# A change to a kernel

A Trainium2 kernel in raw Bass. Each change is traced through the code before it is run; then its result is given, and at the end why.

## The inputs

From the reference program:

~~~python
D_MODEL = 1024
BATCH = 1
SEQ = 512
DEPTH = 1
N_META = 16
GRID_W = 64
Q_BLOCK = 128
ROPE_THETA = 10000.0
MLA_HEADS = 4
Q_LORA = 256
KV_LORA = 128
NOPE_DIM = 128
ROPE_DIM = 64
V_DIM = 128
QK_DIM = NOPE_DIM + ROPE_DIM
GQA_HEADS = 4
GQA_KV_HEADS = 2
GQA_DIM = 128
AXIAL_HALF = GQA_DIM // 2
MLA_WIDTH = MLA_HEADS * V_DIM
GQA_WIDTH = GQA_HEADS * GQA_DIM
MIX_WIDTH = MLA_WIDTH + GQA_WIDTH
IN_SPLITS = (Q_LORA, KV_LORA, ROPE_DIM, GQA_HEADS * GQA_DIM, GQA_KV_HEADS * GQA_DIM, GQA_KV_HEADS * GQA_DIM)
IN_COLS = sum(IN_SPLITS)
IN_OFFSETS = tuple(int(o) for o in np.cumsum(IN_SPLITS)[:-1])
N_EXPERTS = 32
TOP_K = 4
D_FF = D_MODEL
SWIGLU_LIMIT = 7.0
SWIGLU_ALPHA = 1.702
RMS_EPS = 1e-6
LN_EPS = 1e-5
DEEPNORM_ALPHA = (2.0 * DEPTH) ** 0.25
DEEPNORM_BETA = (8.0 * DEPTH) ** -0.25
CHUNK = 64
N_PREV_CHUNKS = 8
BAND = (N_PREV_CHUNKS + 1) * CHUNK
HEAD_DIM = 64
H_A = 8
H_B = 4
V_DIM_B = 2 * HEAD_DIM
W_A = H_A * HEAD_DIM
QK_B = H_B * 2 * HEAD_DIM
REL_CLIP = 128
def setup_inputs(seed=0):
    out = dict(first_inputs(seed))
    for name, value in second_inputs(seed + 1).items():
        if name != "x":
            out[name + "_2"] = value
    return out
def setup_inputs(seed=0):
    import zlib
    import numpy as np
    out = dict(_drawn_inputs(seed))
    spreads = {}
    factors = {'b_router': 3.862,
     'b_gate_up': 8.0,
     'b_down': 5.836,
     'b_gate_2': 6.491,
     'rel_bias_2': 3.876,
     'lambda_q1_2': 8.0,
     'lambda_k1_2': 8.0,
     'lambda_q2_2': 64.0,
     'lambda_k2_2': 51.616,
     'subln_g_2': 5.459,
     'ln1_b_2': 2.712,
     'ln2_b_2': 2.797}
    for name, (base, spread) in spreads.items():
        noise = np.random.default_rng([zlib.crc32(name.encode()), seed]).standard_normal(out[name].shape)
        drawn = base * np.exp(spread * noise) if base else spread * noise
        out[name] = __import__('jax').numpy.asarray(drawn.astype(out[name].dtype))
    for name, factor in factors.items():
        out[name] = (out[name] * factor).astype(out[name].dtype)
    return out
~~~

## The kernel

This version passes the check below. Parts that the changes do not touch are left out, as marked.

~~~python
import math
from contextlib import ExitStack
import concourse.bass as bass
from concourse import mybir
F32 = mybir.dt.float32
I32 = mybir.dt.int32
U32 = mybir.dt.uint32
F32R = mybir.dt.float32r
ALU = mybir.AluOpType
ACT = mybir.ActivationFunctionType
AX = mybir.AxisListType
P = 128
D = 1024
KD = D // P
S = 512
NT = S // P
META = 16
L = S + META
LH = L // 2
QLORA, KVLORA, ROPE, NOPE, VDIM = 256, 128, 64, 128, 128
HM = 4
HG, HKV = 4, 2
ZQA, ZKVA, ZKPE, ZQG, ZKG, ZVG = 0, 256, 384, 448, 960, 1216
ZCOLS = 1472
# ... lines 25 to 31 left out
OVER = ITEMS + 1 - LAST
# ... lines 33 to 36 left out
BW = 2048
CH = 12
CS = 6
# ... lines 40 to 47 left out
DH = 64
# ... lines 49 to 108 left out
def build(nc, A, out):
    ctx = ExitStack()
    with ctx:
        def sb(name, shape, dt=F32):
# ... lines 113 to 122 left out
        PS = ctx.enter_context(nc.psum_tensor("PS", [P, 8, 512], F32))
        ring_at = -(-nc.sbuf_base // 32) * 32
        ring = sb("ring", [P, 2 * CS * BW])
        act_at = -(-nc.sbuf_base // 32) * 32
        act = sb("act", [P, 26624])
        ring_parts = nc.alloc_sbuf_tensor_at("ring_parts", [P, 2 * CS * BW], F32R, offset=ring_at)
# ... lines 129 to 142 left out
        xs = sb("xs", [P, 720])
# ... lines 144 to 146 left out
        def v(at, *shape, parts=P, of=act):
            n = 1
            for x in shape:
                n *= x
            a = of[0:parts, at:at + n]
            if len(shape) == 2:
                a = a.rearrange("p (a b) -> p a b", a=shape[0])
            if len(shape) == 3:
                a = a.rearrange("p (a b c) -> p a b c", a=shape[0], b=shape[1])
            return a
        def part(at, *shape, parts=P):
            return v(at, *shape, parts=parts, of=act_parts)
        HN = v(0, 5, D)
        HT = v(5120, KD, L)
        qnT = v(5120, HM, S)
        knT = v(7168, HM, L)
        qaT = v(9344, 2, S)
        kvaT = v(10368, L)
        kpe, kpe_all = v(10896, L, parts=ROPE), v(10896, L)
        qgT = v(11424, HG, S)
        kgT = v(13472, HKV, L)
        V = v(14528, 5, HM * VDIM)
        Vg = v(17088, 5, HKV * VDIM)
        qrT, qrT_all = v(18368, HM, S, parts=ROPE), v(18368, HM, S)
        Pb = v(20416, 2, L)
        PTb = v(21472, 2, 5 * P)
        sqb = v(20416, 2, 1024)
        cosM, sinM = v(22752, L, parts=ROPE), v(23280, L, parts=ROPE)
# ... lines 175 to 186 stand in the diff
        wkvb = ring[:, 22016:23040]
        w_o_s = ring[:, 12288:20480].rearrange("p (k c) -> p k c", k=KD)
        w_o_lo = ring_parts[:, 12288:20480].rearrange("p (k c) -> p k c", k=KD)
        w_o_hi = [part(at, D) for at in (5120, 6144, 7168, 8192, 14528, 15552, 18368, 19392)]
        H1 = ring[:, 20480:24576].rearrange("p (t d) -> p t d", t=NT)
        O = H1
        ln1G, ln1B = v(20480, D), v(21504, D)
# ... lines 194 to 298 left out
        def count_high(i, c, last=False):
# ... lines 300 to 308 left out
        def past(name, value):
            on, base = BASE.get(name, (name, 0))
            return sem[on], base + value
        def signal(name, by=1):
            given[name] = given.get(name, 0) + by
            return sem[BASE.get(name, (name, 0))[0]]
        def latest(name):
            return past(name, given[name])
        def put(name, b):
            on = signal(name)
            where[name, given[name]] = b
            return on
        def bank_of(name, n):
            return PS[:, where[name, n], :]
        @block.tensor
        def _(eng):
            cur, free = [0], {b: past("ident_in", 16) for b in range(8)}
            def next_bank(of=8):
                b = cur[0] % of
                cur[0] = (b + 1) % 8
                return b
            def mm(o, lhsT, rhs, first=True, last=True, **kw):
                return eng.matmul(o, lhsT, rhs, start=first, stop=last, **kw)
# ... lines 332 to 340 left out
            for t in range(NT):
                eng.wait_ge(*(past("ln0_out", t + 2) if t < NT - 1 else past("ln0_last", 1)))
                for k in range(KD):
                    if t == 0:
                        column.append(next_bank())
                        eng.wait_ge(*free[column[k]])
                        free[column[k]] = past(("hT_act", "hT_dve")[k % 2], k // 2 + 1)
                    ins = eng.transpose(PS[:, column[k], t * P:(t + 1) * P], HN[:, t, k * P:(k + 1) * P], ident)
                    if t == NT - 1:
                        ins.then_inc(put("hT_psum", column[k]), 1)
            def turned_feature(k):
                eng.wait_ge(*past(("hT_act", "hT_dve")[k % 2], k // 2 + 1))
            def turn_meta():
                eng.wait_ge(*past("ln0_out", 1))
                b = next_bank()
                eng.wait_ge(*free[b])
                free[b] = past("hT_dve", 5)
                for k in range(KD):
                    ins = eng.transpose(PS[:, b, k * META:(k + 1) * META], HN[0:META, 4, k * P:(k + 1) * P],
                                        ident[0:META, 0:META])
                ins.then_inc(put("hT_psum", b), 1)
            zb = [(ZQA, P, 0, S), (ZQA + P, P, 0, S), (ZKVA, P, 0, LH), (ZKVA, P, LH, L),
                  (ZKPE, ROPE, 0, LH), (ZKPE, ROPE, LH, L)]
            zb += [(ZQG + h * P, P, 0, S) for h in range(HG)]
# ... lines 365 to 371 stand in the diff
                for k in range(KD):
                    if n == 0:
# ... lines 374 to 381 stand in the diff
                free[b] = past("rms_std", j + 1)
                for m in range(2 if j == 0 else 1):
                    ins = mm(PS[:, b, 0:w], ones, sqb[:, j % 2, m * S:m * S + w], m == 0, m == (j == 0))
                ins.then_inc(put("ss_psum", b), 1)
# ... lines 386 to 391 stand in the diff
                    m, src, w = permG[0:ROPE, 0:ROPE], qrT[:, n - 2, :], S
                b = next_bank()
# ... lines 394 to 410 stand in the diff
                n = P if t < NT else META
# ... lines 412 to 423 stand in the diff
                b = next_bank()
                eng.wait_ge(*free[b])
                free[b] = past("qr_raw", h + 1)
                for k in range(2):
                    ins = mm(PS[0:ROPE, b, :], wqb[:, k, h * QK + NOPE:(h + 1) * QK], qaT[:, k, :], k == 0, k == 1)
                ins.then_inc(put("qr_psum", b), 1)
            for h in range(HM):
                b = next_bank()
                eng.wait_ge(*free[b])
                free[b] = past("qn_out", h + 1)
                for k in range(2):
                    ins = mm(PS[:, b, :], wqb[:, k, h * QK:h * QK + NOPE], qaT[:, k, :], k == 0, k == 1)
# ... lines 436 to 439 left out
            for h in range(HM):
                for a in range(2):
                    b = next_bank()
                    eng.wait_ge(*free[b])
                    free[b] = past("kn_out", 2 * h + a + 1)
                    ins = mm(PS[:, b, 0:LH], wkvb[:, h * 256:h * 256 + NOPE], kvaT[:, a * LH:(a + 1) * LH])
                    ins.then_inc(put("kn_psum", b), 1)
            wv = wkvb.rearrange("p (h c) -> p h c", h=HM)[:, :, NOPE:]
            for t in range(5):
                n = P if t < NT else META
                b = next_bank()
                eng.wait_ge(*free[b])
                free[b] = past("v_out", t + 1)
                mm(PS[0:n, b, :].rearrange("p (h c) -> p h c", h=HM), kvaT[:, t * P:t * P + n], wv).then_inc(
# ... lines 454 to 459 stand in the diff
                    eng.wait_ge(*past("rope_done", 3 + h))
                cur[0] += cur[0] % 2
                cur[0] %= 8
                for a in range(2):
                    b = next_bank()
                    eng.wait_ge(*free[b])
                    free[b] = past("prob", u + 1)
                    keys = slice(a * LH, (a + 1) * LH)
                    if h < HM:
                        mm(PS[:, b, 0:LH], qnT[:, h, t * P:(t + 1) * P], knT[:, h, keys], True, False)
                        ins = mm(PS[:, b, 0:LH], qrT_all[:, h, t * P:(t + 1) * P], kpe_all[:, keys], False, True)
                    else:
                        ins = mm(PS[:, b, 0:LH], qgT[:, h - HM, t * P:(t + 1) * P], kgT[:, (h - HM) // 2, keys])
                ins.then_inc(put("s_psum", b), 1)
            def turn_probs(u):
                eng.wait_ge(*past("prob", u + 1))
                b0 = next_bank()
                eng.wait_ge(*free[b0])
                free[b0] = past("pT_out", 2 * u + 1)
                b1 = next_bank()
# ... lines 480 to 483 left out
                eng.transpose(PS[0:META, b1, 0:P], Pb[:, u % 2, 4 * P:L], ident).then_inc(put("pT_psum", b1), 1)
            def attend(u):
                h = u // NT
                if u == 0:
                    eng.wait_ge(*past("zero_rows", 6))
# ... lines 489 to 503 left out
            for u in range(U + 2):
                if u == HM * NT:
                    eng.wait_ge(*past("rope_done", 14))
# ... lines 507 to 530 left out
            def project(g, t):
                eng.wait_ge(*past("oT_out", NT * g + t + 1))
                rows = slice(t * P, (t + 1) * P)
# ... lines 534 to 612 left out
            def prefixes():
# ... lines 614 to 616 left out
                mm(PS[0:E, 5, 64:65], triu[0:E, 0:E], xc).then_inc(put("prefix_psum", 5), 1)
# ... lines 618 to 884 left out
            def scores_a(q):
# ... lines 886 to 890 left out
                for e in range(2):
                    rows = slice(DH * e, DH * (e + 1))
# ... lines 893 to 1039 left out
            for f in range(4):
                hidden_block(f, held[f], w, slice(S // 2, S)).then_inc(put("ff_psum", held[f]), 1)
            for half in range(2):
# ... lines 1043 to 1048 left out
                first = cur[0]
# ... lines 1050 to 1075 left out
        def _(eng):
            def chunk_src(e, c):
                gu = A["w_gate_up"][0][bass.ds(e, 1)].rearrange("o (p k) c -> (o p) k c", k=KD)
                dn = A["w_down"][0][bass.ds(e, 1)].rearrange("o (h m j) d -> (o m) h j d", h=2, m=P)
                if c < 8:
                    h, kp = c // 4, c % 4
                    return gu[:, 2 * kp:2 * kp + 2, h * D:(h + 1) * D]
# ... lines 1083 to 1089 left out
            w_in_v = A["w_in"][0].rearrange("(k p) c -> p k c", p=P)
            for n, (a, b) in enumerate(((0, ZQG), (ZQG, ZKG), (ZKG, ZCOLS))):
                eng.dma_start(w_in_s[:, :, a:b], w_in_v[:, :, a:b]).then_inc(signal(f"w_in{n}", 16), 16)
                if n == 0:
                    eng.dma_start(cm[:, 1:, :], A["c_mats"][:, 1:, :]).then_inc(signal("mats_in", 16), 16)
            eng.dma_start(lnG, A["ln_emb_g"].rearrange("(o d) -> o d", o=1).to_broadcast([P, D])).then_inc(
                signal("ln0_gb", 16), 16)
            eng.dma_start(lnB, A["ln_emb_b"].rearrange("(o d) -> o d", o=1).to_broadcast([P, D])).then_inc(
                signal("ln0_gb", 16), 16)
# ... lines 1099 to 1113 stand in the diff
            eng.dma_start(chunk_place(3), chunk_src(0, 3)).then_inc(sem["expert_in3"], 16)
            eng.wait_ge(*past("o_ready", 32))
            eng.dma_start(ln1G, A["ln1_g"].to_broadcast([P, D])).then_inc(signal("ln1_gb", 16), 16)
            eng.dma_start(ln1B, A["ln1_b"].to_broadcast([P, D])).then_inc(signal("ln1_gb", 16), 16)
            for m, name in enumerate(("q1", "k1", "q2", "k2")):
                eng.dma_start(lamv[:, m, :], A[f"lambda_{name}_2"].to_broadcast([P, DH])).then_inc(
# ... lines 1120 to 1178 left out
            for n, (kind, c) in enumerate(plan_block2()):
                if n < 2:
                    eng.wait_ge(sem["gate_up_used"], final * 8 + (2 * n + 2))
                if n == 2:
# ... lines 1183 to 1186 left out
                    eng.dma_start(ln2G, A["ln2_g"].to_broadcast([P, D])).then_inc(signal("ln2_gb", 16), 16)
                    eng.dma_start(ln2B, A["ln2_b"].to_broadcast([P, D])).then_inc(signal("ln2_gb", 16), 16)
# ... lines 1189 to 1199 left out
                if n == 14:
                    eng.wait_ge(*past("branch1_psum", KD))
                    eng.dma_start(ln3G, A["ln1_g_2"].to_broadcast([P, D])).then_inc(signal("ln3_gb", 16), 16)
                    eng.dma_start(ln3B, A["ln1_b_2"].to_broadcast([P, D])).then_inc(signal("ln3_gb", 16), 16)
# ... lines 1204 to 1210 left out
                if n == 16:
                    eng.dma_start(ln4G, A["ln2_g_2"].to_broadcast([P, D])).then_inc(signal("ln4_gb", 16), 16)
                    eng.dma_start(ln4B, A["ln2_b_2"].to_broadcast([P, D])).then_inc(signal("ln4_gb", 16), 16)
        @block.scalar
        def _(eng):
# ... lines 1216 to 1228 left out
            def centre(n):
                t = EMBED_ORDER[n]
                rows = P if t < NT else META
                eng.wait_ge(*past("ln0_scale", n + 1))
                A_(HN[0:rows, t, :], HN[0:rows, t, :], ACT.Identity, scale=rst[0:rows, t:t + 1],
                   bias=small[0:rows, 24 + t:25 + t]).then_inc(signal("ln0_out"), 1)
            for n, t in enumerate(EMBED_ORDER):
                rows = P if t < NT else META
                eng.wait_ge(*past("ln0_var", n + 1))
                A_(std[0:rows, t:t + 1], mv[0:rows, t, 1:2], ACT.Sqrt, bias=EPS_LN[0:rows, :]).then_inc(
# ... lines 1239 to 1242 left out
            for k in range(0, KD, 2):
                eng.wait_ge(*past("hT_psum", k + 1))
                A_(HT[:, k, 0:S], bank_of("hT_psum", k + 1), ACT.Identity, scale=embc[:, k:k + 1],
                   bias=embc[:, KD + k:KD + k + 1]).then_inc(signal("hT_act"), 1)
            def raw(n):
                eng.wait_ge(*past("z_psum", n + 1))
                b = bank_of("z_psum", n + 1)
                if n < 2:
                    A_(qaT[:, n, :], b, ACT.Copy).then_inc(signal("z_raw"), 1)
                elif n < 4:
                    A_(kvaT[:, (n - 2) * LH:(n - 1) * LH], b[:, 0:LH], ACT.Copy).then_inc(signal("z_raw"), 1)
                elif n < 6:
                    A_(kpe[:, (n - 4) * LH:(n - 3) * LH], b[0:ROPE, 0:LH], ACT.Copy).then_inc(signal("z_raw"), 1)
                elif n < 10:
                    A_(qgT[:, n - 6, :], b, ACT.Copy).then_inc(signal("z_raw"), 1)
                else:
                    j = n - 10
                    A_(kgT[:, j // 2, j % 2 * LH:(j % 2 + 1) * LH], b[:, 0:LH], ACT.Copy).then_inc(signal("z_raw"), 1)
            def rms_std(j):
                w, dim = (S, QLORA) if j == 0 else (LH, KVLORA) if j < 3 else (S, P) if j < 7 else (LH, P)
                eng.wait_ge(*past("ss_psum", j + 1))
                b = bank_of("ss_psum", j + 1)
# ... lines 1265 to 1290 stand in the diff
                A_(V[0:n, t, :], bank_of("v_psum", t + 1)[0:n, :], ACT.Copy).then_inc(signal("v_out"), 1)
            def probs(u):
                eng.wait_ge(*past("max", u + 1))
                if u >= 2:
                    eng.wait_ge(*past("pT_psum", u - 1))
                b = where["s_psum", u + 1]
                sc = (QK if u // NT < HM else P) ** -0.5
                A_(Pb[:, u % 2, :].rearrange("p (a k) -> p a k", a=2), PS[:, b - 1:b + 1, 0:LH], ACT.Exp,
                          bias=small[:, u % 2:u % 2 + 1], scale=sc, accum_out=small[:, 4 + u % 4:5 + u % 4]).then_inc(
                              signal("prob"), 1)
            def out_heads(u):
# ... lines 1302 to 1305 left out
                A_(O[:, t, h * P:(h + 1) * P], b[:, 0:P], ACT.Copy, scale=small[:, 8 + u % 4:9 + u % 4]).then_inc(
                    signal("o_out"), 1)
            def square_heads(g, t):
                eng.wait_ge(*past("o_out", 16 * (g + 1)))
                A_(v(16576, 512), O[:, t, g * 512:(g + 1) * 512], ACT.Square,
# ... lines 1311 to 1315 left out
            def turned_heads(g, t):
                n = NT * g + t + 1
                eng.wait_ge(*past("oT_psum", n))
                A_(oThi[:, 4 * g:4 * g + 4, t * P:(t + 1) * P], four(bank_of("oT_psum", n)), ACT.Copy).then_inc(
                    signal("oT_hi"), 1)
            def w_o_high(k):
                A_(w_o_hi[k], w_o_s[:, k, :], ACT.Copy, scale=gq[:, 5 + k:6 + k]).then_inc(signal("wo_high"), 1)
            U = (HM + HG) * NT
            for u in range(U + 2):
# ... lines 1325 to 1328 left out
                if u == 17:
                    eng.wait_ge(*past("wo_in", 16))
# ... lines 1331 to 1346 left out
            A_(C2, maskb, ACT.Sin, scale=0.5).then_inc(signal("sines"), 1)
            def chunk_high(i, c, first=False, last=False):
# ... lines 1349 to 1357 left out
                A_(W1hi[c % CS], W1[c], ACT.Copy).then_inc(sem["high"], 1)
            def turned_tile(t):
                eng.wait_ge(*past("h1T_psum", 2 * t + 1))
                A_(H1T[:, 0:4, t * P:(t + 1) * P], four(bank_of("h1T_psum", 2 * t + 1)), ACT.Copy).then_inc(
# ... lines 1362 to 1382 left out
            for t in range(NT):
                eng.wait_ge(*past("tile_routed", 3 * t + 3))
                A_(listing[:, TOPK * t:TOPK * (t + 1), 0:E], OH[:, TOPK * t:TOPK * (t + 1), :], ACT.Copy,
                   scale=TOKID1[:, t:t + 1]).then_inc(signal("token_hot"), 1)
            eng.wait_ge(*past("bias_one", 1))
            for hh in range(2):
                cols = slice(hh * D, (hh + 1) * D)
                A_(bias2[0:2 * E, cols], bgu[:, cols], ACT.Copy).then_inc(signal("bias_hi"), 1)
            chunk_high(0, 3, first=True)
            for hf in range(2):
                eng.wait_ge(*past("rows_psum", hf + 1))
                A_(xg[:, hf * 512:(hf + 1) * 512], bank_of("rows_psum", hf + 1), ACT.Copy).then_inc(
                    signal("rows_out"), 1)
            def rows_high(n):
                eng.wait_ge(sem["rows_turned"], n + 1)
                A_(xThi.rearrange("p k s -> p (k s)"), PS[:, 6:8, :].rearrange("p a b -> p (a b)"),
                   ACT.Copy).then_inc(sem["xT_high"], 1)
            eng.wait_ge(*past("count_psum", 1))
            A_(cntc, bank_of("count_psum", 1)[0:E, 0:1], ACT.Copy).then_inc(signal("count_out"), 1)
# ... lines 1402 to 1404 left out
            def sigmoid(i, hh, again=True):
# ... lines 1406 to 1409 left out
                A_(sg[:, hh, :].rearrange("s (b m) -> s b m", b=2), gate_up[:, :, :, 0], ACT.Sigmoid,
                   scale=1.702).then_inc(sem[f"sig_done{hh}"], 1)
            def act_high(i, hh):
                eng.wait_ge(sem[f"act_turned{hh}"], i)
                A_(aThi[:, hh, :], PS[:, 6 + hh, :], ACT.Copy).then_inc(sem[f"aT_high{hh}"], 1)
            def take_product(i):
                eng.wait_ge(sem["down_used"], 4 * i)
                eng.wait_ge(sem["added"], 16 * i - 16)
                A_(yb, PS[:, 4:6, :].rearrange("p a b -> p (a b)"), ACT.Copy,
                   scale=slot_gate[:, bass.ds(i - 2, 1)]).then_inc(sem["down_free"], 1)
# ... lines 1420 to 1438 left out
            A_(prefix, bank_of("prefix_psum", 1)[:, 0:E + 1], ACT.Copy).then_inc(signal("prefix_out"), 1)
            A_(prec, bank_of("prefix_psum", 1)[0:E, 64:65], ACT.Copy).then_inc(signal("prefix_out"), 1)
# ... lines 1441 to 1443 left out
            A_(bd3, bd, ACT.Copy).then_inc(signal("bd_high"), 1)
            eng.wait_ge(*past("gated", 1))
            for m in (0, 2):
                A_(Gf3[:, :, m * E:(m + 1) * E], Gf, ACT.Copy).then_inc(signal("gates_high"), 1)
# ... lines 1448 to 1512 left out
            def keep(name, f):
                eng.wait_ge(*past(f"{name}_psum", f + 1))
                A_(kept[name][:, f, :], bank_of(f"{name}_psum", f + 1), ACT.Copy,
                   scale=DH ** -0.5 if name == "qa2" else 1.0).then_inc(signal(f"{name}_out"), 1)
# ... lines 1517 to 1520 left out
            for n in range(2):
                eng.wait_ge(*past("y_psum", n + 1))
                A_(yhi[:, n * 512:(n + 1) * 512], PS[:, 4 + n, :], ACT.Copy,
                   scale=slot_gate[:, bass.ds(final, 1)]).then_inc(signal("y_hi"), 1)
# ... lines 1525 to 1547 left out
            def out_a(q):
# ... lines 1549 to 1554 left out
                for e in range(2):
                    h, c = 2 * pair + e, 8 + 2 * (q % 2) + e
                    A_(XN[:, t, h * DH:(h + 1) * DH], bank_of("oa_psum", 2 * q + 1)[:, e * DH:(e + 1) * DH], ACT.Copy,
                       scale=small[:, c:c + 1]).then_inc(signal("oa_out"), 1)
            def partner_rows2(m):
# ... lines 1560 to 1567 left out
                for at in (0, DH):
                    for a, b in ((0, 8), (8, 0)):
                        eng.dma_start(sinb[at + b:at + b + 8], x[at + a:at + a + 8]).then_inc(
# ... lines 1571 to 1594 left out
            def square_b(u):
# ... lines 1596 to 1598 left out
                A_(hank[:, 0:P], b[:, 0:P], ACT.Square, accum_out=small[:, 48 + 4 * t + h:49 + 4 * t + h]).then_inc(
                    signal("act_step"), 1)
                eng.wait_ge(*latest("act_step"))
                A_(XN[:, t, 512 + h * P:512 + (h + 1) * P], b[:, 0:P], ACT.Copy).then_inc(signal("ob_raw"), 1)
            def heads_high(g):
                for t in range(NT):
                    eng.wait_ge(*past("o2T_psum", NT * g + t + 1))
                    A_(o2hi[g][:, :, o2_rows(t, g)], four(bank_of("o2T_psum", NT * g + t + 1)), ACT.Copy,
                       scale=subg if g else 1.0).then_inc(signal("o2T_hi"), 1)
            UB = HB * NT
            for u in range(UB + 2):
# ... lines 1610 to 1620 left out
                if u < UB and u % 2:
                    eng.wait_ge(*past("gate0_psum", u // 2 + 1))
                    A_(G2[:, u // 2, :], bank_of("gate0_psum", u // 2 + 1), ACT.Copy).then_inc(signal("gate0_raw"), 1)
            A_(small[:, 48:64], small[:, 48:64], ACT.Sqrt, scale=1.0 / P, bias=EPS_2).then_inc(signal("ob_std"), 1)
# ... lines 1625 to 1638 left out
            for f in range(KD):
                eng.wait_ge(*past("merged", f + 1))
                A_(mhi[:, f, :], M2[:, f, :], ACT.Copy).then_inc(signal("m_hi"), 1)
# ... lines 1642 to 1649 left out
            for half in range(2):
                for n in range(16):
# ... lines 1652 to 1654 left out
                    A_(hhi[:, n, :], hid[:, n, :], ACT.Copy).then_inc(signal("ff_hi"), 1)
# ... lines 1656 to 1668 left out
        def _(eng):
# ... lines 1670 to 1676 left out
            def normalise(X, G, n_ln, t):
# ... lines 1678 to 1682 left out
                ts(x, x, mv[0:n, t, 0:1], rst[0:n, t:t + 1], ALU.subtract, ALU.mult).then_inc(signal("dve_step"), 1)
# ... lines 1684 to 1686 left out
            def affine(X, G, B, n_ln, t, pieces=1, to=None):
# ... lines 1688 to 1694 left out
                for x, g in zip(parts_, gains):
                    stt(x, x, mv[0:n, t, 0:1], g, ALU.subtract, ALU.mult).then_inc(signal("dve_step"), 1)
# ... lines 1697 to 1705 left out
            def centring(n):
                t = EMBED_ORDER[n]
                rows = P if t < NT else META
                eng.wait_ge(*past("ln0_std", n + 1))
                eng.reciprocal(rst[0:rows, t:t + 1], std[0:rows, t:t + 1]).then_inc(signal("dve_step"), 1)
                eng.wait_ge(*latest("dve_step"))
                if n == 4:
                    ts(HN[:, t, :], HN[:, t, :], mv[:, t, 0:1], rst[:, t:t + 1], ALU.subtract, ALU.mult).then_inc(
                        signal("ln0_last"), 1)
                    return
                stt(small[0:rows, 24 + t:25 + t], mv[0:rows, t, 0:1], -1.0, rst[0:rows, t:t + 1], ALU.mult,
                    ALU.mult).then_inc(signal("ln0_scale"), 1)
            for n, t in enumerate(EMBED_ORDER):
# ... lines 1719 to 1721 left out
                    centring(n - 1)
            centring(4)
            def across(x):
                return x.rearrange("p (k o) -> p k o", o=1).to_broadcast([P, KD, META])
            eng.wait_ge(*past("embed_in", 16))
            for k in range(1, KD, 2):
# ... lines 1728 to 1733 stand in the diff
            eng.wait_ge(*latest("dve_step"))
            tt(HT[:, :, S:L], HT[:, :, S:L], across(embc[:, KD:2 * KD]), ALU.add).then_inc(signal("hT_dve"), 1)
            def job(j):
                if j == 0:
                    return [qaT[:, 0, :], qaT[:, 1, :]], [gq[:, 0:1], gq[:, 1:2]], 2
                if j < 3:
                    return [kvaT[:, (j - 1) * LH:j * LH]], [gq[:, 2:3]], 2 + j
                if j < 7:
# ... lines 1742 to 1757 stand in the diff
                eng.wait_ge(*past("gains_in", 16))
                eng.wait_ge(*past("rms_std", j + 1))
                eng.reciprocal(rb[:, j % 2, 0:w], rb[:, j % 2, 0:w]).then_inc(signal("dve_step"), 1)
                eng.wait_ge(*latest("dve_step"))
                for m, (x, g) in enumerate(zip(xs, gs)):
                    ins = stt(x, x, g, rb[:, j % 2, 0:w], ALU.mult, ALU.mult)
                    if m == len(xs) - 1:
                        ins.then_inc(signal("normed"), 1)
            def rope_sine(n):
                if n < 6:
                    eng.wait_ge(*past("rope_psum", n + 1))
                    b = bank_of("rope_psum", n + 1)
# ... lines 1770 to 1776 stand in the diff
                    o, x, s_ = rb[:, n % 2, 0:S], qg_partner[:, n - 6, :], sinG[:, 0:S]
                else:
                    a = n % 2 * LH
                    o, x, s_ = rb[:, n % 2, 0:LH], kg_partner[:, (n - 10) // 2, a:a + LH], sinG[:, a:a + LH]
# ... lines 1781 to 1795 stand in the diff
            for n in range(2 * HM):
                eng.wait_ge(*past("kn_psum", n + 1))
                eng.tensor_copy(knT[:, n // 2, n % 2 * LH:(n % 2 + 1) * LH], bank_of("kn_psum", n + 1)[:, 0:LH]).then_inc(
                    signal("kn_out"), 1)
            def row_max(u):
                eng.wait_ge(*past("s_psum", u + 1))
# ... lines 1802 to 1805 left out
                eng.tensor_reduce(small[:, 2 + u % 2:3 + u % 2], PS[:, b - 1:b + 1, 0:LH], AX.XY, ALU.max).then_inc(
# ... lines 1807 to 1810 left out
            eng.wait_ge(*past("zero_rows", 6))
# ... lines 1812 to 1822 left out
            def take_heads(g, t):
                n, rows = NT * g + t + 1, slice(t * P, (t + 1) * P)
                eng.wait_ge(*past("oT_hi", n))
                tt(oTlo[g][:, :, rows], four(bank_of("oT_psum", n)), oThi[:, 4 * g:4 * g + 4, rows].bitcast(F32),
                   ALU.subtract).then_inc(signal("oT_out"), 1)
            def w_o_low(k):
                eng.wait_ge(*past("wo_high", k + 1))
                stt(w_o_lo[:, k, :], w_o_s[:, k, :], gq[:, 5 + k:6 + k], w_o_hi[k].bitcast(F32), ALU.mult,
                    ALU.subtract).then_inc(signal("wo_low"), 1)
# ... lines 1832 to 1857 left out
            def chunk_low(i, c, last=False):
                eng.wait_ge(sem["high"], count_high(i, c, last))
                tt(W1lo[c], W1[c], W1hi[c % CS].bitcast(F32), ALU.subtract).then_inc(sem["low"], 1)
# ... lines 1861 to 1890 left out
            eng.wait_ge(*past("h0_scaled", NT))
# ... lines 1892 to 1942 left out
            def rows_low(n):
                eng.wait_ge(sem["xT_high"], n + 1)
                tt(xTlo.rearrange("p k s -> p (k s)"), PS[:, 6:8, :].rearrange("p a b -> p (a b)"),
                   xThi.rearrange("p k s -> p (k s)").bitcast(F32), ALU.subtract).then_inc(sem["xT_low"], 1)
# ... lines 1947 to 1975 left out
            def name_over():
                eng.wait_ge(*past("extra_psum", 1))
                of = bank_of("extra_psum", 1)
# ... lines 1979 to 1984 left out
            def add_over(t):
                of = bank_of("over_psum", t + 1)[:, 0:2 * OVER]
# ... lines 1987 to 2116 left out
            for t in range(NT):
                eng.wait_ge(*past(f"sum{t}_in", 16))
                for n in range(2):
                    x = XN[:, t, n * 512:(n + 1) * 512]
                    at = (3 * n + t if t < 3 else 6 + n) + 1
# ... lines 2122 to 2209 left out
            def heads_low(g, tiles=range(NT)):
                for t in tiles:
                    rows = o2_rows(t, g)
                    eng.wait_ge(*past("o2T_hi", NT * g + t + 1))
                    stt(o2lo[g][:, :, rows], four(bank_of("o2T_psum", NT * g + t + 1)), subg if g else 1.0,
                        o2hi[g][:, :, rows].bitcast(F32), ALU.mult, ALU.subtract).then_inc(signal("o2T_lo"), 1)
# ... lines 2216 to 2244 left out
            for f in range(KD):
                eng.wait_ge(*past("m_hi", f + 1))
                tt(mlo[:, f, :], M2[:, f, :], mhi[:, f, :].bitcast(F32), ALU.subtract).then_inc(signal("m_lo"), 1)
# ... lines 2248 to 2265 left out
            for half in range(2):
                for n in range(16):
# ... lines 2268 to 2270 left out
                    tt(hlo[:, n, :], hid[:, n, :], hhi[:, n, :].bitcast(F32), ALU.subtract).then_inc(signal("ff_lo"), 1)
# ... lines 2272 to 2288 left out
        @block.gpsimd
        def _(eng):
            tt, ts = eng.tensor_tensor, eng.tensor_scalar
            def shift(X, B, n_ln, nt):
                eng.wait_ge(*past(f"ln{n_ln}_gb", 32))
                for t in range(nt):
# ... lines 2295 to 2301 stand in the diff
                ts(row, row, ALPHA, None, ALU.mult).then_inc(signal("rows_scaled"), 1)
            eng.wait_ge(*past("hT_psum", 9))
            eng.wait_ge(*past("rows_scaled", 2))
            for t in range(NT + 1):
                if t < NT:
                    tt(HN[:, t, :], HN[:, t, :], lnG, ALU.mult).then_inc(signal("h0_grown"), 1)
                if t:
                    eng.wait_ge(*past("h0_grown", t))
                    tt(HN[:, t - 1, :], HN[:, t - 1, :], lnB, ALU.add).then_inc(signal("h0_scaled"), 1)
# ... lines 2311 to 2316 stand in the diff
                if n < 2:
                    eng.wait_ge(*past("z_raw", 6))
                    x, c = kpe[:, n * LH:(n + 1) * LH], cosM[:, n * LH:(n + 1) * LH]
                elif n < 6:
                    eng.wait_ge(*past("qr_raw", n - 1))
                    x, c = qrT[:, n - 2, :], cosM[:, 0:S]
# ... lines 2323 to 2325 left out
                else:
                    eng.wait_ge(*past("normed", n - 2))
                    a = n % 2 * LH
                    x, c = kgT[:, (n - 10) // 2, a:a + LH], cosG[:, a:a + LH]
                pn, w = x.shape[0], x.shape[1]
                if n:
                    eng.wait_ge(*latest("rope_done"))
# ... lines 2333 to 2339 stand in the diff
            eng.dma_start(hank.bitcast(I32), A["positions_2"].to_broadcast([P, S])).then_inc(signal("pos_in", 16), 16)
            eng.wait_ge(*past("pos_in", 16))
            eng.tensor_copy(maskb, hank.bitcast(I32)).then_inc(signal("pool_step"), 1)
            eng.wait_ge(*latest("pool_step"))
            ts(C2, maskb, INV, None, ALU.mult).then_inc(signal("pool_step"), 1)
# ... lines 2345 to 2347 left out
            ts(S2, S2, ROUND, None, ALU.subtract).then_inc(signal("pool_step"), 1)
            eng.wait_ge(*latest("pool_step"))
            for part in TWO_PI_PARTS:
                ts(maskb, S2, -part, None, ALU.mult).then_inc(signal("pool_step"), 1)
# ... lines 2352 to 2406 left out
            def count_past():
# ... lines 2408 to 2415 left out
                ts(first_item[:, LAST:E], first_item[:, LAST:E], last_at, -1.0, ALU.subtract, ALU.add).then_inc(
# ... lines 2417 to 2449 left out
            def over_table(t):
                if t > 1:
                    eng.wait_ge(*past("over_psum", t - 1))
                hot, tok = over_hot[t % 2], over_tok[t % 2]
# ... lines 2454 to 2464 left out
            tt(Gf3[:, :, E:2 * E], Gf, Gf3[:, :, 0:E].bitcast(F32), ALU.subtract).then_inc(signal("gates_split"), 1)
            eng.wait_ge(*past("bd_high", 1))
            tt(bd3[0:E, :], bd[0:E, :], bd3[0:E, :].bitcast(F32), ALU.subtract).then_inc(signal("bd_low"), 1)
# ... lines 2468 to 2554 left out
def constants():
# ... lines 2556 to 2562 left out
    part = i.copy()
    rot = i % 64 < 16
    part[rot] = (i[rot] // 64) * 64 + (i[rot] % 64 + 8) % 16
# ... lines 2566 to 2607 left out
    A = {name: nc.dram_tensor(name, a.shape, mybir.dt.from_np(a.dtype), kind="ExternalInput").ap()
         for name, a in arrays.items()}
# ... lines 2610 to 2613 left out
~~~

## The check

Each version is built for the chip and then run in the instruction-level simulator with its race detector on. The run must end, and the outputs must be finite and agree with the reference within bounds. A version can fail by a data race, a semaphore race, a deadlock, NaN or inf, wrong values, a read of memory that it has not written, or a refusal by the build. The simulator fills memory that was never written with NaN and refuses most reads of bytes that still belong to an earlier tile. The race detector takes semaphore waits and drains, with what follows from them, as order. Queue order serves between TensorE's matmuls and transposes, except in the row-tile case below; on another engine it does not order a compute instruction's write after an earlier compute instruction's read, whatever the distance. It also counts as data races, when nothing orders them, two engines on one PSUM bank and 32-partition quadrant, reads included; two matmuls from different row tiles of one tiling mode into one bank and quadrant; and two Pool instructions in which different Q7 cores both read or both write the same 16 partitions, the cores being counted from each operand's start partition. A wait on an engine's compute instruction covers its earlier compute instructions. Most reads of SBUF or PSUM bytes last written under another tensor's name are refused, padding included.

## Change 1, to the kernel above

~~~diff
--- before.py
+++ after.py
@@ -175,12 +175,22 @@
         cosG, sinG = v(23808, L), v(24336, L)
         rb = v(24864, 2, L)
         t1b = v(25920, L)
-        kpe_sin = v(4096, 2, LH, parts=ROPE)
-        lnG, lnB = v(14528, D), v(15552, D)
+        kpe_sin = [v(4624, LH, parts=ROPE), v(11776, LH, parts=ROPE, of=ring)]
+        lnG, lnB = v(22752, D), v(23776, D)
         gqa_rows, partner_rows = v(11424, HG * S + HKV * L), ring[:, 8192:8192 + HG * S + HKV * L]
         qg_partner = partner_rows[:, 0:HG * S].rearrange("p (h s) -> p h s", h=HG)
         kg_partner = partner_rows[:, HG * S:].rearrange("p (h s) -> p h s", h=HKV)
         w_in_s = ring[:, 0:KD * ZCOLS].rearrange("p (k c) -> p k c", k=KD)
+        w_in_lo = ring_parts[:, 0:KD * ZCOLS].rearrange("p (k c) -> p k c", k=KD)
+        W_IN_PLACES = ((ZKVA, ZQG, 23040), (ZQG, ZKG, 12288), (ZKG, ZVG, 16384), (ZVG, ZCOLS, 18432))
+        W_IN_SPLIT = ((ZKVA, ZQG),) + tuple((ZQG + h * P, ZQG + (h + 1) * P) for h in range(HG)) + (
+            (ZKG, ZVG), (ZVG, ZCOLS))
+        def w_in_hi(a, b):
+            first, last, at = next(x for x in W_IN_PLACES if x[0] <= a < x[1])
+            w = last - first
+            return ring_parts[:, at:at + KD * w].rearrange("p (k c) -> p k c", k=KD)[:, :, a - first:b - first]
+        x_hi = [part(at, L) for at in (14528, 15056, 15584, 16112, 18368, 18896, 19424, 4096)]
+        x_lo = part(5120, KD, L)
         oThi = ring_parts[:, 8192:8192 + KD * S].rearrange("p (k s) -> p k s", k=KD)
         oTlo = [part(9216, 4, S), part(22528, 4, S)]
         wqb = ring[:, 20480:22016].rearrange("p (k c) -> p k c", k=2)
@@ -365,7 +375,7 @@
             zb += [(ZKG + j * P, P, a, a + LH) for j in range(HKV) for a in (0, LH)]
             def z_block(n):
                 c, w, a, b_ = zb[n]
-                eng.wait_ge(*past(f"w_in{0 if c < ZQG else 1 if c < ZKG else 2}", 16))
+                eng.wait_ge(*past("w_in0", 16))
                 b = next_bank()
                 eng.wait_ge(*free[b])
                 free[b] = past("z_raw", n + 1)
@@ -374,8 +384,33 @@
                         turned_feature(k)
                     ins = mm(PS[0:w, b, 0:b_ - a], w_in_s[:, k, c:c + w], HT[:, k, a:b_], k == 0, k == KD - 1)
                 ins.then_inc(put("z_psum", b), 1)
+            def z_wait(c):
+                eng.wait_ge(*past("w_in_low", 1 if c < ZQG else 2 + (c - ZQG) // P if c < ZKG else 6))
+            def z_high(n):
+                c, w, a, b_ = zb[n]
+                z_wait(c)
+                b = next_bank()
+                eng.wait_ge(*free[b])
+                free[b] = past("z_raw", n + 1)
+                wh = w_in_hi(c, c + w)
+                for k in range(KD):
+                    if n == 2:
+                        eng.wait_ge(*past("x_high", k + 1))
+                    if n == 3 and k == 0:
+                        eng.wait_ge(*past("x_high", KD + 1))
+                    mm(PS[0:w, b, 0:b_ - a], wh[:, k, :], x_hi[k][:, a:b_], k == 0, False)
+                    mm(PS[0:w, b, 0:b_ - a], w_in_lo[:, k, c:c + w], x_hi[k][:, a:b_], False, False)
+                return b
+            def z_low(n, b):
+                c, w, a, b_ = zb[n]
+                wh = w_in_hi(c, c + w)
+                for k in range(KD):
+                    if n == 2:
+                        eng.wait_ge(*past("x_low", k + 1))
+                    ins = mm(PS[0:w, b, 0:b_ - a], wh[:, k, :], x_lo[:, k, a:b_], False, k == KD - 1)
+                ins.then_inc(put("z_psum", b), 1)
             def sum_squares(j):
-                eng.wait_ge(*past("squared", j + 1))
+                eng.wait_ge(*past("squared", j + 2))
                 w = S if j == 0 or 3 <= j < 7 else LH
                 b = next_bank()
                 eng.wait_ge(*free[b])
@@ -386,6 +421,7 @@
             def partner(n):
                 if n < 2:
                     eng.wait_ge(*past("z_raw", 6))
+                    eng.wait_ge(*past("mats_in", 16))
                     m, src, w = permG[0:ROPE, 0:ROPE], kpe[:, n * LH:(n + 1) * LH], LH
                 else:
                     eng.wait_ge(*past("qr_raw", n - 1))
@@ -394,17 +430,17 @@
                 eng.wait_ge(*free[b])
                 free[b] = past("rope_sin", n + 1)
                 mm(PS[0:m.shape[0], b, 0:w], m, src).then_inc(put("rope_psum", b), 1)
-            for n in range(7):
-                z_block(n)
-                if n == 0:
-                    turn_meta()
-                if n == 1:
-                    eng.wait_ge(*past("hT_dve", 5))
+            z_block(0)
+            turn_meta()
+            z_block(1)
+            latent = [z_high(n) for n in range(2, 6)]
             eng.wait_ge(*past("mats_in", 16))
-            for j in range(7):
-                z_block(7 + j)
-                sum_squares(j)
-            eng.wait_ge(*past("zero_rows", 4))
+            sum_squares(0)
+            for n in range(2, 6):
+                z_low(n, latent[n - 2])
+            for n in range(6, 14):
+                z_low(n, z_high(n))
+                sum_squares(n - 5)
             for n in range(2):
                 partner(n)
             for t in range(5):
@@ -412,12 +448,16 @@
                 b = next_bank()
                 eng.wait_ge(*free[b])
                 free[b] = past("vg_raw", t + 1)
+                if t == 0:
+                    eng.wait_ge(*past("w_in_low", 7))
+                wh, rows = w_in_hi(ZVG, ZCOLS), slice(t * P, t * P + n)
                 for k in range(KD):
-                    ins = mm(PS[0:n, b, 0:HKV * VDIM], HT[:, k, t * P:t * P + n], w_in_s[:, k, ZVG:ZCOLS],
-                             k == 0, k == KD - 1)
+                    mm(PS[0:n, b, 0:HKV * VDIM], x_hi[k][:, rows], wh[:, k, :], k == 0, False)
+                    mm(PS[0:n, b, 0:HKV * VDIM], x_hi[k][:, rows], w_in_lo[:, k, ZVG:ZCOLS], False, False)
+                    ins = mm(PS[0:n, b, 0:HKV * VDIM], x_lo[:, k, rows], wh[:, k, :], False, k == KD - 1)
                 ins.then_inc(put("vg_psum", b), 1)
-                if t < 4:
-                    sum_squares(7 + t)
+                if t < 2:
+                    sum_squares(9 + t)
             eng.wait_ge(*past("wq_in", 32))
             eng.wait_ge(*past("normed", 1))
             for h in range(HM):
@@ -454,6 +494,8 @@
                     put("v_psum", b), 1)
             def scores(u):
                 h, t = u // NT, u % NT
+                if u == 0:
+                    eng.wait_ge(*past("zero_rows", 4))
                 if h < HM and t == 0:
                     eng.wait_ge(*past("qn_out", h + 1))
                     eng.wait_ge(*past("kn_out", 2 * h + 2))
@@ -1099,15 +1141,16 @@
             eng.dma_start(gq[:, :], A["gain_columns"]).then_inc(signal("gains_in", 16), 16)
             eng.dma_start(wqb, A["w_q_b"][0].rearrange("(k p) c -> p k c", p=P)).then_inc(signal("wq_in", 16), 16)
             eng.dma_start(wkvb, A["w_kv_b"][0]).then_inc(signal("wq_in", 16), 16)
+            eng.wait_ge(*past("h0_scaled", NT))
             eng.dma_start(v(22752, 2, L, parts=ROPE), A["c_rope_m"]).then_inc(signal("rope_in", 16), 16)
             eng.dma_start(v(23808, 2, L), A["c_rope_g"]).then_inc(signal("rope_in", 16), 16)
-            eng.dma_start(w_o_s, A["w_o"][0].rearrange("(k p) c -> p k c", p=P)).then_inc(signal("wo_in", 16), 16)
             eng.wait_ge(*past("z_psum", 14))
             eng.wait_ge(*past("vg_psum", 5))
             eng.wait_ge(*past("normed", 11))
             for at in range(0, P, 32):
                 eng.dma_start(partner_rows[at:at + 32, :], gqa_rows[at ^ 32:(at ^ 32) + 32, :]).then_inc(
                     signal("partners_in", 16), 16)
+            eng.dma_start(w_o_s, A["w_o"][0].rearrange("(k p) c -> p k c", p=P)).then_inc(signal("wo_in", 16), 16)
             for c in range(3):
                 eng.dma_start(chunk_place(c), chunk_src(0, c)).then_inc(sem[f"expert_in{c}"], 16)
             eng.wait_ge(*past("rope_done", 14))
@@ -1265,26 +1308,65 @@
                 if j >= 2:
                     eng.wait_ge(*past("normed", j - 1))
                 A_(rb[:, j % 2, 0:w], b[:, 0:w], ACT.Sqrt, scale=1.0 / dim, bias=EPS_1).then_inc(signal("rms_std"), 1)
-            eng.wait_ge(*past("zero_rows", 4))
-            for n in range(7):
+            def square(j, n):
+                w, m = (S, n) if j == 0 else (LH if j < 3 or j >= 7 else S, 0)
+                if j >= 2:
+                    eng.wait_ge(*past("ss_psum", j - 1))
+                A_(sqb[:, j % 2, m * S:m * S + w], bank_of("z_psum", n + 1)[:, 0:w], ACT.Square).then_inc(
+                    signal("squared"), 1)
+            def w_in_high(g):
+                a, b = W_IN_SPLIT[g]
+                eng.wait_ge(*past(f"w_in{0 if a < ZQG else 1 if a < ZKG else 2}", 16))
+                A_(w_in_hi(a, b), w_in_s[:, :, a:b], ACT.Copy).then_inc(signal("w_in_high"), 1)
+            def x_high(k):
+                eng.wait_ge(*past(("hT_act", "hT_dve")[k % 2], k // 2 + 1))
+                if k == KD - 1:
+                    eng.wait_ge(*past("hT_psum", 9))
+                A_(x_hi[k][:, 0:S], HT[:, k, 0:S], ACT.Copy).then_inc(signal("x_high"), 1)
+            def meta_high():
+                eng.wait_ge(*past("hT_dve", 5))
+                for k in range(KD):
+                    ins = A_(x_hi[k][:, S:L], HT[:, k, S:L], ACT.Copy)
+                ins.then_inc(signal("x_high"), 1)
+            for g in range(3):
+                w_in_high(g)
+            for k in range(KD - 1):
+                x_high(k)
+            raw(0)
+            square(0, 0)
+            x_high(KD - 1)
+            meta_high()
+            for g in range(3, 5):
+                w_in_high(g)
+            raw(1)
+            square(0, 1)
+            for g in range(5, 7):
+                w_in_high(g)
+            eng.wait_ge(*past("zero_rows", 2))
+            rms_std(0)
+            for n in range(2, 6):
                 raw(n)
-            for j in range(7):
-                raw(7 + j)
-                rms_std(j)
+                if n < 4:
+                    square(n - 1, n)
+            for n in range(6, 14):
+                raw(n)
+                square(n - 3, n)
+                rms_std(n - 5)
             for t in range(5):
                 n = P if t < NT else META
                 eng.wait_ge(*past("vg_psum", t + 1))
                 A_(Vg[0:n, t, :], bank_of("vg_psum", t + 1)[0:n, 0:HKV * VDIM], ACT.Copy).then_inc(
                     signal("vg_raw"), 1)
-                if t < 4:
-                    rms_std(7 + t)
+                if t < 2:
+                    rms_std(9 + t)
+            eng.wait_ge(*past("rope_done", 2))
             for h in range(HM):
                 eng.wait_ge(*past("qr_psum", h + 1))
                 A_(qrT[:, h, :], bank_of("qr_psum", h + 1)[0:ROPE, :], ACT.Copy).then_inc(signal("qr_raw"), 1)
             for h in range(HM):
                 eng.wait_ge(*past("qn_psum", h + 1))
                 A_(qnT[:, h, :], bank_of("qn_psum", h + 1), ACT.Copy).then_inc(signal("qn_out"), 1)
-            eng.wait_ge(*past("h0_scaled", NT))
+            eng.wait_ge(*past("zero_rows", 4))
             for t in range(5):
                 n = P if t < NT else META
                 eng.wait_ge(*past("v_psum", t + 1))
@@ -1728,6 +1810,13 @@
                 eng.wait_ge(*past("hT_psum", k + 1))
                 ts(HT[:, k, 0:S], bank_of("hT_psum", k + 1), embc[:, k:k + 1], embc[:, KD + k:KD + k + 1], ALU.mult,
                    ALU.add).then_inc(signal("hT_dve"), 1)
+            def w_in_low(g):
+                a, b = W_IN_SPLIT[g]
+                eng.wait_ge(*past("w_in_high", g + 1))
+                tt(w_in_lo[:, :, a:b], w_in_s[:, :, a:b], w_in_hi(a, b).bitcast(F32), ALU.subtract).then_inc(
+                    signal("w_in_low"), 1)
+            for g in range(3):
+                w_in_low(g)
             eng.wait_ge(*past("hT_psum", 9))
             tt(HT[:, :, S:L], bank_of("hT_psum", 9)[:, 0:KD * META].rearrange("p (k s) -> p k s", k=KD),
                across(embc[:, 0:KD]), ALU.mult).then_inc(signal("dve_step"), 1)
@@ -1742,16 +1831,6 @@
                     return [qgT[:, j - 3, :]], [gq[:, 3:4]], 4 + j
                 m = j - 7
                 return [kgT[:, m // 2, m % 2 * LH:(m % 2 + 1) * LH]], [gq[:, 4:5]], 4 + j
-            def square(j):
-                xs, _, need = job(j)
-                eng.wait_ge(*past("z_raw", need))
-                if j >= 2:
-                    eng.wait_ge(*past("ss_psum", j - 1))
-                for m, x in enumerate(xs):
-                    w = x.shape[1]
-                    tok = tt(sqb[:, j % 2, m * S:m * S + w], x, x, ALU.mult)
-                    if m == len(xs) - 1:
-                        tok.then_inc(signal("squared"), 1)
             def scale(j):
                 xs, gs, _ = job(j)
                 w = xs[0].shape[1]
@@ -1770,7 +1849,7 @@
                 else:
                     eng.wait_ge(*past("partners_in", 64))
                 if n < 2:
-                    o, x, s_ = kpe_sin[:, n, :], b[0:ROPE, 0:LH], sinM[:, n * LH:(n + 1) * LH]
+                    o, x, s_ = kpe_sin[n], b[0:ROPE, 0:LH], sinM[:, n * LH:(n + 1) * LH]
                 elif n < 6:
                     o, x, s_ = rb[0:ROPE, n % 2, 0:S], b[0:ROPE, :], sinM[:, 0:S]
                 elif n < 10:
@@ -1781,15 +1860,20 @@
                 if n >= 4:
                     eng.wait_ge(*past("rope_done", n - 1))
                 tt(o, x, s_, ALU.mult).then_inc(signal("rope_sin"), 1)
+            for g in range(3, 5):
+                w_in_low(g)
+            eng.wait_ge(*past("z_psum", 2))
+            eng.wait_ge(*past("x_high", KD + 1))
+            for k in range(KD):
+                tt(x_lo[:, k, :], HT[:, k, :], x_hi[k].bitcast(F32), ALU.subtract).then_inc(signal("x_low"), 1)
+            for g in range(5, 7):
+                w_in_low(g)
             for j in range(11):
-                square(j)
-                if j:
-                    scale(j - 1)
-                if j == 7:
+                scale(j)
+                if j == 8:
                     eng.wait_ge(*past("rope_in", 32))
                     for n in range(2):
                         rope_sine(n)
-            scale(10)
             eng.wait_ge(*latest("normed"))
             for n in range(2, 6):
                 rope_sine(n)
@@ -2295,7 +2379,7 @@
                     n = P if t < NT else META
                     eng.wait_ge(*past(f"ln{n_ln}_scaled", t + 1))
                     tt(X[0:n, t, :], X[0:n, t, :], B[0:n, :], ALU.add).then_inc(signal(f"ln{n_ln}_out"), 1)
-            for rows in (qrT_all, kpe_all, V[:, 4, :], Vg[:, 4, :]):
+            for rows in (kpe_all, Vg[:, 4, :]):
                 eng.memset(rows, 0.0).then_inc(signal("zero_rows"), 1)
             eng.wait_ge(*past("ln0_gb", 32))
             for row in (lnG, lnB):
@@ -2311,6 +2395,9 @@
             eng.wait_ge(*past("rope_in", 32))
             for n in range(14):
                 if n == 2:
+                    eng.wait_ge(*past("vg_psum", 5))
+                    for rows in (qrT_all[ROPE:P], V[:, 4, :]):
+                        eng.memset(rows, 0.0).then_inc(signal("zero_rows"), 1)
                     eng.wait_ge(*past("ss_psum", 11))
                     for m in range(2):
                         eng.memset(PTb[:, m, 4 * P:5 * P], 0.0).then_inc(signal("zero_rows"), 1)
@@ -2333,7 +2420,7 @@
                 tt(t1b[0:pn, 0:w], x, c, ALU.mult).then_inc(signal("pool_step"), 1)
                 eng.wait_ge(*latest("pool_step"))
                 eng.wait_ge(*past("rope_sin", n + 1))
-                tt(x, t1b[0:pn, 0:w], kpe_sin[:, n, :] if n < 2 else rb[0:pn, n % 2, 0:w], ALU.add).then_inc(
+                tt(x, t1b[0:pn, 0:w], kpe_sin[n] if n < 2 else rb[0:pn, n % 2, 0:w], ALU.add).then_inc(
                     signal("rope_done"), 1)
             eng.wait_ge(*past("rope_done", 14))
             eng.wait_ge(*past("cols_in", 16))
~~~

### Trace

1. Hunks in order.
- Layout: `kpe_sin` to act 4624 and ring 11776; `lnG`, `lnB` to 22752, 23776; new F32R views `w_in_lo` (over `w_in_s`), `w_in_hi` (ring 23040, 12288, 16384, 18432), `x_hi` (eight act places), `x_lo` (over `HT`).
- PE: `z_block` waits `w_in0`; new `z_high`, `z_low`; `sum_squares` waits `squared` j+2; new block order; Vg matmuls split; `scores` waits `zero_rows` 4.
- Sync: rope tables after `h0_scaled`; `w_o_s` load moved later.
- ACT: `square`, `w_in_high`, `x_high`, `meta_high`; new waits.
- DVE: `w_in_low`, `x_lo` subtraction; `square` removed.
- Pool: two memsets moved to n == 2; `kpe_sin[n]`.

2. Places. `w_in_hi`: 23040+8·192 = 24576, the ring's end; 12288..16384; 16384..18432; 18432..20480, short of `wqb` at 20480. `w_in_s` ends at 11776; `kpe_sin[1]` is 11776..12040; `partner_rows` is 8192..11296. `x_hi`: 14528..16640 (below `V[:, 4]`'s end, over 16576..16640 of it), 18368..19952, and 4096..4624 in `HN[:, 4]`. `Vg[:, 4]` is 18112..18368, clear of all. `kpe_sin[0]` is 4624..4888. All in bounds.

3. Names. `act_parts` and `ring_parts` alias `act` and `ring`. Is any read made under the other name? `x_lo` is written under `act_parts` after `HT` is read under `act`; PE's last `HT` read is `z_block(1)`, and DVE waits `z_psum` 2; ACT's `HT` reads are covered by `x_high` 9. Later `qaT` (9344), `kvaT`, `kpe`, `qgT`, `kgT` lie above `HT`'s end 9344. `qnT`, `knT` are rewritten under `act`. `w_in_lo[:, :, a:b]` covers columns 256..1472; `z_block` reads columns 0..256 only, still under `ring`. `qrT_all`: rows 0..64 come from `qr_raw`, rows 64..128 from the new memset, columns 18368..20416, all under `act`. `V[:, 0:4]` come from `v_out`, `V[:, 4]` from the memset then 16 rows. `wkvb` ends at 23040. `HN[:, 4]` is read by `turn_meta` only; Pool runs t < NT. `H1` = ring 20480..24576 overlaps `w_in_hi` at 23040, but `out_heads` writes all of `O` under `ring` first. `w_o_s` is reloaded by DMA under `ring`. No stale read shows.

4. Race of `w_in_lo` with `z_block` reads: columns are disjoint (256 upward against 0..256). ACT's read of `w_in_s[a:b]` precedes the in-place write through `w_in_high` g+1. `z_wait`: c<448 gives 1; heads give 2..5; kg gives 6; the Vg loop itself waits 7. These match g+1.

5. Counts of `squared`: square(0,0)=1, (0,1)=2, (1,2)=3, (2,3)=4, then (n−3,n) for n=6..13 gives j=3..10 as 5..12, so j+2 holds. `square(0, n)` writes `sqb[:, 0, nS..]`. `z_psum` order: 1, 2, then `z_low` 2..5, 6..13; it matches n+1. `square` reads the same bank as `raw(n)` on the same engine.

6. Bank release. `free[b] = past("z_raw", n + 1)`, but `square(j, n)` now reads that bank after `raw(n)` has signalled. Is the next PE write to the bank ordered after `square`? Banks: columns 0..7, `cur` back to 0. z0: bank 0. meta: bank 1. z1: bank 2. `z_high` 2..5: banks 3,4,5,6. ss0: bank 7. `z_high(6)`: bank 0, whose square is `squared` 1; `sum_squares(0)` waited `squared` 2. Covered. ss1: bank 1. `z_high(7)`: bank 2, `squared` 2, covered. ss2: bank 3 (z2, `squared` 3); it waits `squared` 4. `z_high(8)`: bank 4 (z3, `squared` 4), waited in ss2. ss3: bank 5, z4 has no square. z9: bank 6, z5 none. ss4: bank 7. z10: bank 0 (z6, `squared` 5), waited in ss3. ss5: 1. z11: bank 2 (z7, 6), ss4. ss6: 3. z12: bank 4 (z8, 7), ss5. ss7: 5. z13: bank 6 (z9, 8), ss6. ss8: 7, waits 10. partner 0: bank 0 (z10, 9), covered. partner 1: bank 1. Vg0: bank 2 (z11, 10), covered by ss8. ss9: bank 3, waits 11. Vg1: bank 4 (z12, 11), covered. ss10: bank 5, waits 12. Vg2: bank 6 (z13, 12), covered. Every reuse is closed.

7. `sqb` reuse: `square(j)` waits `ss_psum` j−1. For j=1 the slot is fresh; `sqb` is 20416..22464, and `qrT_all` ends at 20416.

8. Deadlock? ACT: `w_in_high` 0..2 need DMAs; `x_high(0..6)` need `hT_act`/`hT_dve` ≤4; DVE gives those before `w_in_low`. `raw(0)` needs z0. `x_high(7)` needs `hT_psum` 9 (meta bank 1 waits `hT_dve` 1). `meta_high` needs `hT_dve` 5, after `w_in_low(0..2)`, whose ACT side is done. `x_high` counts: 0..6 give 1..7, k=7 gives 8, meta 9. `z_high(2)` reads columns 0..264, `z_high(3)` waits 9. DVE `x_lo` needs `z_psum` 2 and `x_high` 9. `rms_std(0)` needs ss0, after `z_high(2..5)`; their banks 3..6 are free on `hT`. `square(2,3)` waits `ss_psum` 1. Loop n=6: `square(3,6)` waits `ss_psum` 2 = ss1, issued after `z_low(6)`, needing `squared` 3: given. n=7: `square(4,7)` waits ss2, which follows z7; fine. `rms_std(j)` waits `normed` j−1; `scale` needs only `rms_std`. At j==8 DVE waits `rope_psum` 1, 2; partner banks 0, 1 need `z_raw` 11 and `rms_std` 6. `rms_std(9)` needs `normed` 8, `rms_std(10)` `normed` 9: given before. ACT's `rope_done` 2: Pool n=0,1 need `rope_sin` 1,2 only. Pool's memsets at n==2 need `vg_psum` 5. `z_block(1)` lost `hT_dve` 5 but reads columns 0..512. No cycle.

9. `scale(j)` lost `z_raw`: `rms_std` j+1 comes from ACT after the matching `raw`, so it covers it.

10. `x_hi[7]` over `HN[:, 4]`: written after `hT_psum` 9, which follows `turn_meta`, itself after `ln0_out` 1, the centring of that tile. `kpe_sin[0]` follows likewise through `rope_psum`. `kpe_sin[1]` is fresh ring space. Its later add has `t1b` and `kpe_sin` both at partition 0.

11. `lnG`/`lnB` against rope DMAs (22752..24864): sync waits `h0_scaled` 4, the last Pool read of `lnB`, covering earlier ones. `lnB` ends at 24800, below `rb`. Lines 1719-1721 are left out.

12. Pool memset of `qrT_all[64:128]` over `x_hi[4..6]`: after `vg_psum` 5 (PE reads; DVE's reads precede via `x_low`). ACT's `qr_raw` writes rows 0..64, disjoint, after its own `vg_psum` 5 wait. The Q7 rule: the memset starts at partition 64, so core 0 writes partitions 64..79. Which other Pool instructions write 64..79 from another core (core 4)? Before it: the first memsets, the `lnG`/`lnB` scalings, `HN` updates. After it, directly: `memset(V[:, 4, :])`, 128 partitions, where core 4 writes 64..79. The loop is `for rows in (qrT_all[ROPE:P], V[:, 4, :]): eng.memset(...)` with no wait between the two. The check counts two Pool instructions in which different cores both write the same 16 partitions, cores counted from each operand's start partition; it names partitions, not bytes. Core 0 and core 4 both write 64..79, unordered. The `PTb` memsets that follow wait only on `ss_psum` 11, which does not follow from this memset. Earlier writes are ordered by `latest`-type waits: `rope_done` 2's write covers rows 0..64 only, by cores 0..3.

13. Remaining: `V` writes wait `zero_rows` 4; `scores(0)` too; Vg and `kpe` writes follow `zero_rows` 2. `w_o_s` follows `vg_psum` 5. The dropped lo·lo term is small; ACT writes the float32r highs, and no casting DMA is added.

14. Weighing. Counts, banks, names and waits close in steps 2-11. The pair of memsets in step 12 has no wait between them on any schedule and meets the stated Q7 rule; the doubt is whether that rule also needs shared bytes. The forecast is a data race at the `qrT_all[ROPE:P]` memset.

Verdict before the run: it fails with a data race (chance of passing: 27 in 100).

### Result

The version failed with a data race.

~~~text
RaceCondition: Serialization hazard (Pool instruction with Q7 core 0 writing SBUF partitions 64-79 then Pool instruction with Q7 core 4 writing SBUF partitions 64-79): the earlier instruction is Pool instruction #22 and engine Pool is only synchronized with Pool instructions through #20 when the current instruction issues; two Q7 cores both reading, or both writing, the same 16 SBUF partitions at the same time can corrupt data and hang the Pool engine (seen on trn2 hardware). Make the Pool engine wait for the earlier instruction's completion before it issues the current one.
Earlier instruction:
I-12541 :  PL Memset wait:S[product_psum]>=19 out=[dt.float32@act_set+1722304:[[26624, 64], [1, 2048]]] mode=Const constant=0  update:S[zero_rows]++1
Current instruction:
I-12542 :  PL Memset out=[dt.float32@act_set+16576:[[26624, 128], [1, 512]]] mode=Const constant=0  update:S[zero_rows]++1
~~~

## Trying a fix

Step 12 found this: Pool instruction #22 is the `qrT_all[ROPE:P]` memset, core 0 on partitions 64-79, and `V[:, 4, :]` follows with core 4 there, while Pool is synchronized only through #20. A repair can wait for the first memset's `zero_rows` before the second issues.

~~~diff
--- before.py
+++ after.py
@@ -2399,4 +2399,5 @@
                     for rows in (qrT_all[ROPE:P], V[:, 4, :]):
                         eng.memset(rows, 0.0).then_inc(signal("zero_rows"), 1)
+                        eng.wait_ge(*latest("zero_rows"))
                     eng.wait_ge(*past("ss_psum", 11))
                     for m in range(2):
~~~

Pool waits for `zero_rows` 3 before the `V[:, 4, :]` memset and for 4 before the `PTb` memsets, so cores 0 and 4 cannot overlap on partitions 64-79. Counts 3 to 6 stay as they are, and the waits need only Pool's own earlier memsets, so no cycle arises. The remaining risk is a fault later in the run that this stop hid, in the attention or the left-out lines. Chance of passing: 85 in 100.

The patched version passed the check.

The pass confirms that a completion wait between the two memsets cures the fault; the patched version was not run on a chip. The wait after the second memset is more than the hazard needs: `V[:, 4, :]` and the `PTb` memsets all start at partition 0, and the first wait already covers `qrT_all[ROPE:P]`. What goes is the overlap of the `qrT_all[ROPE:P]` and `V[:, 4, :]` memsets with each other and with the `PTb` memsets. The wait need not be on `zero_rows` itself, as the try has it: by the check, a wait on a later Pool compute instruction covers the first memset too.

## Why change 1 failed

The rule, from the check, goes by partitions and not bytes: two Pool instructions in which different Q7 cores both read or both write the same 16 need a completion wait or an explicit drain between them. Before the change `qrT_all` was cleared whole, so both operands started at partition 0. The Trainium skill's "GPSIMD Engine Reference" calls consecutive Pool instructions no barrier between cores; on trn2 such an overlap has corrupted data and hung the engine, depending on timing.

The trace in hindsight. Step 12 decided it. The result settles the doubt in step 14: the rule needs no shared bytes.

Some statements are false, none affecting the outcome. Step 3 says "`HN[:, 4]` is read by `turn_meta` only"; `centre` also reads `HN[0:rows, t, :]` in place for the `META` tile. Step 8 says Pool n=0,1 "need `rope_sin` 1,2 only"; they also wait `rope_in` 32 and `z_raw` 6. Step 8 also says "`scale` needs only `rms_std`"; it waits `gains_in` 16 too. And it says "`z_block(1)` lost `hT_dve` 5"; that wait stood after `z_block(1)` and guarded the later blocks, which from `z_high(3)` on follow a wait for `x_high` 9 instead. Step 9 says "`scale(j)` lost `z_raw`"; the wait stood in the removed `square`.

Step 10 rested on `EMBED_ORDER`, and step 3's claim that `out_heads` writes all of `O` first rested on the head loop; both are left out. Step 12's further exposure, `qrT_all[ROPE:P]` against the `PTb` memsets, is closed in the patched version by the same wait.

To carry over. When a change moves the start partition of a Pool operand, count the Q7 cores from that start and compare them with the other Pool instructions that no wait orders against it. Where different cores both read or both write the same 16 partitions, even at other columns, look for a completion wait or an explicit drain between the two.
